# A change to a kernel

A Trainium2 kernel in raw Bass. Each change is traced through the code before it is run; then its result is given, and at the end why.

## The inputs

From the reference program:

~~~python
D_MODEL = 2048
BATCH = 1
SEQ = 256
DEPTH = 1
DEC_BATCH = 8
DEC_SEQ = 1
PAST_LEN = 2048
PAGE_SIZE = 128
CONV_W = 4
SSD_HEAD_DIM = 64
SSD_INNER = D_MODEL // 2
SSD_HEADS = SSD_INNER // SSD_HEAD_DIM
SSD_GROUPS = 2
SSD_HPG = SSD_HEADS // SSD_GROUPS
SSD_STATE = 128
SSD_CHUNK = 128
SSD_CONV_DIM = SSD_INNER + 2 * SSD_GROUPS * SSD_STATE
GDN_DK = 128
GDN_DV = 128
GDN_VDIM = D_MODEL // 2
GDN_HEADS = GDN_VDIM // GDN_DV
GDN_CHUNK = 64
GDN_CONV_DIM = GDN_HEADS * (2 * GDN_DK + GDN_DV)
D_MIX = SSD_INNER + GDN_VDIM
IN_SPLITS = (SSD_INNER, SSD_CONV_DIM, SSD_HEADS, GDN_CONV_DIM, GDN_HEADS, GDN_HEADS, GDN_VDIM)
IN_DIM = SSD_INNER + SSD_CONV_DIM + SSD_HEADS + GDN_CONV_DIM + 2 * GDN_HEADS + GDN_VDIM
PEER_HEADS = 8
PEER_NKEYS = 128
PEER_EXPERTS = PEER_NKEYS * PEER_NKEYS
PEER_DKEY = 256
PEER_TOPK = 16
PEER_BLOCK = 128
EPS = 1e-6
kernel_name = "hymba_ssd_gdn_peer_adaln_step"
~~~

The reference program's inputs, by name, type and shape:

~~~text
x_prompt: float32 [1, 256, 2048]
x_sample: float32 [8, 1, 2048]
c_prompt: float32 [1, 2048]
c_sample: float32 [8, 2048]
state_ssd: float32 [1, 8, 16, 64, 128]
state_ssd_conv: float32 [1, 8, 3, 1536]
state_gdn: float32 [1, 8, 8, 128, 128]
state_gdn_conv: float32 [1, 8, 3, 3072]
w_ada: float32 [1, 2048, 12288]
b_ada: float32 [1, 12288]
norm1_w: float32 [1, 2048]
norm2_w: float32 [1, 2048]
w_in: float32 [1, 2048, 6688]
ssd_conv_w: float32 [1, 4, 1536]
ssd_conv_b: float32 [1, 1536]
ssd_dt_bias: float32 [1, 16]
ssd_A_log: float32 [1, 16]
ssd_D: float32 [1, 16]
ssd_norm_w: float32 [1, 1024]
gdn_conv_w: float32 [1, 4, 3072]
gdn_dt_bias: float32 [1, 8]
gdn_A_log: float32 [1, 8]
gdn_norm_w: float32 [1, 128]
w_out: float32 [1, 2048, 2048]
peer_w_q: float32 [1, 2048, 2048]
peer_sub_keys: float32 [1, 8, 2, 128, 128]
peer_u: float32 [1, 16384, 2048]
peer_v: float32 [1, 16384, 2048]
final_norm_w: float32 [2048]
~~~

## The kernel

This version passes the check below. Parts that the changes do not touch are left out, as marked.

~~~python
from contextlib import ExitStack
import concourse.bass as bass
from concourse import mybir
ALU = mybir.AluOpType
ACT = mybir.ActivationFunctionType
F32 = mybir.dt.float32
F32R = mybir.dt.float32r
BF16 = mybir.dt.bfloat16
U32 = mybir.dt.uint32
SB = 56280
AX = mybir.AxisListType.X
P = 128
D = 2048
KT = D // P
TP, TS = 256, 8
T = TP + TS
NC = 9
CH = 128
HS, HG = 16, 8
CT = 36
TQ, TK, TV, TX, TB, TC = 0, 8, 16, 24, 32, 34
RAW = 3 + TP + 4 * TS
CV = RAW - 3
# ... lines 24 to 26 left out
TILES = ((TP, TS), (0, P), (P, P))
GT = 8
NG = TP // GT
TG = 32
# ... lines 31 to 38 stand in the diff
T_REST = T_ADA2 + 48
T_Q = T_OUT + N_OUT
T_U = T_Q + N_Q
L_OUT = N_CONV + N_GATE
L_Q = L_OUT + N_OUT
L_E = L_Q + N_Q
# ... lines 45 to 68 left out
class Steps:
    def __init__(self, eng, sem):
        self.eng, self.sem, self.base, self.k = eng, sem, 0, 0
    def mark(self, ins):
        ins.then_inc(self.sem, 1)
        self.k += 1
    def settle(self):
        self.eng.wait_ge(self.sem, self.base + self.k)
    def link(self, ins):
        self.mark(ins)
        self.settle()
# ... lines 80 to 82 left out
    def leave(self, count):
        assert self.k == self.per, (self.k, self.per)
        self.base, self.k = self.out + count * self.per, 0
def build(nc, a, o):
    with ExitStack() as ctx:
        sem_of = {}
        def sem(name):
            name = REUSED[name][0] if name in REUSED else name
            if name not in sem_of:
                sem_of[name] = ctx.enter_context(nc.semaphore(name))
            return sem_of[name]
        def past(name):
            return REUSED[name][1]
        ps = ctx.enter_context(nc.psum_tensor("ps", [P, 8, 512], F32))
        left = [0]
        at = (nc.sbuf_base + 31) // 32 * 32
        placed = [0]
        def view(off, *dims, parts=P, of=F32):
            n = 1
            for d in dims:
                n *= d
            assert off + (n if of is not BF16 else n // 2) <= SB, (off, n)
            placed[0] += 1
            v = nc.alloc_sbuf_tensor_at(f"sb{placed[0]}", [parts, n], of, offset=at + 4 * off, align_bytes=8)[:, :]
            if len(dims) == 2:
                v = v.rearrange("p (a b) -> p a b", b=dims[1])
            elif len(dims) == 3:
                v = v.rearrange("p (a b c) -> p a b c", b=dims[1], c=dims[2])
            elif len(dims) == 4:
                v = v.rearrange("p (a b c d) -> p a b c d", b=dims[1], c=dims[2], d=dims[3])
            return v
# ... lines 114 to 136 left out
        hT = take(KT, T)
        mod = take(96, NC)
# ... lines 139 to 154 left out
        n1w, n2w, fnw, bada = pview(16), pview(16), pview(16), pview(96)
        convw = pview(CT * 4)
        convb, dcol, ynw, onw = pview(CT), pview(8), pview(8), pview(1)
        rbias, ralog = pview(1)[0:32], pview(1)[0:32]
# ... lines 159 to 162 left out
        xT = take(KT, T)
# ... lines 164 to 171 left out
        left[0] = tmp_off
        raw, cac = take(4, RAW), take(4, CV)
        cso, csi = take(CT, 9, 3), take(CT, 8, 3)
        left[0] = zg_off
        wsm = take(KT, 32)
        cT = take(KT, NC)
        xbr, abr, polyr, z1r, z2r = (take(T, parts=32) for _ in range(5))
        rbias2 = take(2, parts=32)
        left[0] = br_off
        whi, whi_f = take_r(2, KT, P)
        wlo, _ = take_r(2, KT, P)
        left[0] = tmp_off + 6700
        sgr = take(T, parts=32)
        smp = take(24, parts=32)
# ... lines 186 to 193 left out
        spr, dAr = take(T, parts=32), take(T, parts=32)
        csr = take(TP, parts=32)
        hTl = view(hT_off, KT, T, of=F32R)
# ... lines 197 to 203 stand in the diff
        assert left[0] <= SB, left[0]
        left[0] = hT_off
        xdt, xwf = take(2, 1024), take(2, 1024)
        left[0] = tmp_off
# ... lines 208 to 213 left out
        left[0] = hT_off
        kf, vf, kb, Dm, LT, QK, Tm, Tt = (take(4, 128) for _ in range(8))
        left[0] = tmp_off
# ... lines 217 to 220 left out
        left[0] = tail_off + 1280
# ... lines 222 to 226 left out
        left[0] = hT_off
        gst1 = take(32, 128)
        assert left[0] <= hT_off + KT * T
        left[0] = tmp_off
# ... lines 231 to 237 left out
        left[0] = tmp_off
# ... lines 239 to 248 left out
        left[0] = Aoh_off
# ... lines 250 to 256 left out
        hs = view(Boh_off, D, parts=TS)
        x1t = view(hT_off, 2, D)
        stage = view(xT_off, 128, TG)
        left[0] = cv_off
# ... lines 261 to 282 left out
        left[0] = sqb_off
# ... lines 284 to 291 left out
        left[0] = cand_off
# ... lines 293 to 298 left out
        left[0] = sk_off
# ... lines 300 to 315 left out
        def _(sp):
            landed = [sem(f"w_landed{s}") for s in range(SLOTS)]
            gemm_done = sem("gemm_done")
            lo_ready = sem("lo_ready")
            sp.dma_start(cT, a["condT"]).then_inc(sem("ld_cond"), 16)
            def tiles(src, free, n0, count, t0=0, first=0):
                with sp.Fori(first, count // SLOTS) as i:
                    for s in range(SLOTS):
                        sp.wait_ge(free, i * SLOTS + (n0 + s - SLOTS + 1))
                        sp.dma_start(wring[:, s, :, :], src[i * SLOTS + (t0 + s)]).then_inc(landed[s], 16)
            def four(src, free, n0, t0=0):
                for s in range(SLOTS):
                    sp.wait_ge(free, n0 + s - SLOTS + 1)
                    sp.dma_start(wring[:, s, :, :], src[t0 + s]).then_inc(landed[s], 16)
            for s in range(SLOTS):
                sp.dma_start(wring[:, s, :, :], a["w_ada"][s]).then_inc(landed[s], 16)
                if s == 0:
                    sp.dma_start(cst, a["consts"]).then_inc(sem("ld_const"), 16)
                    sp.dma_start(par, a["params"]).then_inc(sem("ld_par"), 16)
                if s == 1:
                    sp.dma_start(xT, a["xT"]).then_inc(sem("ld_x"), 16)
# ... lines 337 to 347 stand in the diff
            v_rows = a["peer_v"].rearrange("(a b) d -> b a d", b=P)
            def expert(n, src, at):
                sp.wait_ge(lo_ready, n - SLOTS + 1)
                sp.dma_start(wring[:, at % SLOTS, :, :].rearrange("p k n -> p (k n)"), src).then_inc(landed[at % SLOTS], 16)
# ... lines 352 to 356 left out
            for u in range(NE + 3):
# ... lines 358 to 366 left out
                if u == S_ROWS + 5:
                    sp.wait_ge(sem("hs_ready"), 4)
                    sp.dma_start(a["hs_dram"], hs[0:TS]).then_inc(sem("hs_stored"), 16)
# ... lines 370 to 397 left out
            for tb in range(2):
                for half in range(2):
                    sp.wait_ge(sem("y_ready"), 2 * tb + half + 1 + past("y_ready"))
                    sp.dma_start(o["y_p"][tb * P:(tb + 1) * P, half * (D // 2):(half + 1) * (D // 2)],
                                 x2[:, tb, half * (D // 2):(half + 1) * (D // 2)]).then_inc(sem("y_stored"), 16)
# ... lines 403 to 405 left out
        def _(pe):
            landed = [sem(f"w_landed{s}") for s in range(SLOTS)]
            gemm_done = sem("gemm_done")
            sq_n = [0]
            norms = [0]
            def mm(out, l, r, start=True, stop=True):
# ... lines 412 to 420 stand in the diff
                for k in range(KT):
                    last = mm(out, wlo[:, b, k, :], high[:, k, :], False, k == KT - 1)
                last.then_inc(gemm_done, 1)
# ... lines 424 to 436 left out
            def ada_part(s):
                for j in range(4):
                    last = pe.matmul(ps[32 * j:32 * j + 32, 6, :], sT[:, 4 * s + j, :],
                                     wring[:, s, :, :].rearrange("p (k c) n -> p k (c n)", k=4)[:, j, :],
                                     start=s == 0, stop=s == SLOTS - 1, tile_position=(0, 32 * j))
                last.then_inc(gemm_done, 1)
            def ada_turn(n, col):
                pe.wait_ge(sem("ada_sb"), n)
                for j in range(4):
                    last = mm(ps[:, 7, bass.ds(col + j * NC, NC)], adasb[:, j * P:(j + 1) * P], sel)
                last.then_inc(sem("ada_ps"), 1)
            def ada_first(first, last):
                with pe.Fori(first, last) as i:
                    for s in range(SLOTS):
                        pe.wait_ge(landed[s], i * 16 + 16)
                        ada_part(s)
                    ada_turn(i + 1, i * (SLOTS * NC))
# ... lines 454 to 466 stand in the diff
            pe.wait_ge(sem("raw_ready"), 3 * (N_CONV + SLOTS))
            with pe.Fori(0, N_GATE // SLOTS) as i:
                for s in range(SLOTS):
                    pe.wait_ge(sem("zg_ready"), i * SLOTS + s + 1)
                    tile(ps[:, s, 0:T], s % 2, i * SLOTS + (N_CONV + s), h1h, hTl)
                    pe.wait_ge(sem("norm_sqrt"), i * SLOTS + (s + 1))
                    pe.wait_ge(sem("sq_ready"), i * SLOTS + (KT + s + 1))
                    mm(ps[:, 4 + (s + 1) % 2, 0:T], ones, sqb[:, s, :]).then_inc(sem("sq_used"), 1)
            norms[0] += N_GATE
            sq_n[0] += N_GATE
            pe.wait_ge(sem("small_rows"), 1)
# ... lines 478 to 486 left out
            pe.wait_ge(sem("zg_ready"), N_GATE + SLOTS)
            pe.wait_ge(sem("cv_ready"), 2 * CT + 8)
# ... lines 489 to 539 left out
            pe.wait_ge(sem("y_evac"), 24)
            for j in range(4):
                tr(ps[0:8, 0, j * 128:(j + 1) * 128], cv[:, TB + j, TP:T]).then_inc(sem("bc_ps"), 1)
            def ada(i, j):
# ... lines 544 to 550 stand in the diff
            pe.wait_ge(sem("hso_ready"), 2)
            with pe.Fori(0, 4) as i:
                pe.wait_ge(sem("kf_ready"), i * 2 + 2)
                pe.wait_ge(sem("kb_ready"), i + 1)
# ... lines 555 to 574 left out
                for l in range(1, LV):
# ... lines 576 to 588 left out
                    for p in range(4):
                        last = mm(ps[:, 1, p * 128:(p + 1) * 128], Xb[:, p, :], Tt[:, p, :])
                    last.then_inc(sem("tt_ps"), 1)
                    if l % 2:
                        ada(i, (0, 3, 0, 6, 0, 9)[l])
                pe.wait_ge(sem("t_ready"), i * (2 * LV) + 2 * LV)
                pe.wait_ge(sem("rv_ready"), i * 2 + 1)
                for h in range(2):
# ... lines 597 to 603 stand in the diff
                last.then_inc(sem("s_ps"), 1)
                for h in range(2):
                    mm(ps[:, 5, (2 * h) * 128:(2 * h + 1) * 128], VN[:, 2 * h, :], QK[:, 2 * h, :])
                pe.wait_ge(sem("s_ready"), i + 1)
                for h in range(2):
                    last = mm(ps[:, 0, 256 + h * 128:256 + (h + 1) * 128], kf[:, 2 * h + 1, :], S1[:, h, :])
# ... lines 610 to 615 left out
                for h in range(2):
                    out = ps[:, 5, (2 * h + 1) * 128:(2 * h + 2) * 128]
                    mm(out, S1[:, h, :], qg[:, h, :], True, False)
                    last = mm(out, VN[:, 2 * h + 1, :], QK[:, 2 * h + 1, :], False, True)
                last.then_inc(sem("o_ps"), 1)
                for h in range(2):
                    last = mm(ps[:, 1, h * 128:(h + 1) * 128], kd[:, 2 * h + 1, :], VN[:, 2 * h + 1, :])
                last.then_inc(sem("s_ps"), 1)
            def ada_rest(g):
# ... lines 625 to 631 stand in the diff
            norm(4)
            pe.wait_ge(sem("qkp_ready"), 1)
            mm(ps[:, 1, 0:64], ones, qkp).then_inc(sem("qk_ps"), 1)
            pe.wait_ge(sem("kq_ready"), 1)
            pe.wait_ge(sem("ld_gst"), 128)
            for j in range(64):
                if j == 32:
                    ada_rest(1)
                last = mm(ps[:, 2, 2 * j:2 * j + 2], gst[j // 32][:, j % 32, :], kq[:, j, :])
            last.then_inc(sem("skq_ps"), 1)
            pe.wait_ge(sem("vns_ready"), 1)
            tr(ps[0:64, 3, 0:128], vn).then_inc(sem("vrow_ps"), 1)
# ... lines 644 to 650 stand in the diff
                    pe.wait_ge(sem("x1_done"), i * SLOTS + s + 1)
                    tile(ps[:, s, 0:T], s % 2, i * SLOTS + (L_OUT + s), mixh, mixl)
            norm(KT)
            def scores(i, s):
                pe.wait_ge(sem("q_staged"), i * SLOTS + s + 1)
                pe.wait_ge(sem("score_used"), i * SLOTS + s + 1)
                for half in range(2):
# ... lines 658 to 661 left out
            pe.sem_inc(sem("score_ps"), SLOTS)
            pe.wait_ge(sem("ld_sk"), 16)
            pe.wait_ge(sem("norm_sqrt"), norms[0])
            pe.wait_ge(sem("hl_ready"), 8)
# ... lines 666 to 672 left out
            def u_tile(u):
                n, b = L_E + u, u % 2
                pe.wait_ge(sem("hi_ready"), n + 1)
                if u < 2:
                    pe.wait_ge(sem("q_ready"), N_Q + SLOTS)
# ... lines 678 to 682 left out
                pe.wait_ge(sem("lo_ready"), n + 1)
# ... lines 684 to 801 left out
                        pe.wait_ge(sem("lo_ready"), n + 1)
# ... lines 803 to 812 left out
                    pe.wait_ge(sem("lo_ready"), n + 1)
# ... lines 814 to 822 left out
        def _(act):
            gemm_done = sem("gemm_done")
# ... lines 825 to 833 left out
            def root(scale, bias, bank=4):
# ... lines 835 to 837 left out
                if k >= 2:
                    act.wait_ge(sem("norm_free"), k - 1)
# ... lines 840 to 846 left out
            act.sem_inc(sem("raw_ready"), 3 * SLOTS)
            act.sem_inc(sem("zg_ready"), SLOTS)
            act.sem_inc(sem("q_ready"), SLOTS)
            act.sem_inc(sem("cv_ready"), 8)
            act.sem_inc(sem("gdn_free"), 1)
            act.wait_ge(sem("ld_cond"), 16)
            act.wait_ge(sem("s_zero"), 1)
            act.activation(sT[:, :, 0:NC], cT, ACT.Silu).then_inc(sem("cond_ready"), 1)
            def ada_first(first, last):
                with act.Fori(first, last) as i:
                    act.wait_ge(gemm_done, i * SLOTS + SLOTS)
                    act.copy(adasb, ps[:, 6, :]).then_inc(sem("ada_sb"), 1)
            ada_first(0, 4)
            act.wait_ge(sem("ld_const"), 16)
            act.wait_ge(sem("ld_x"), 16)
# ... lines 862 to 876 stand in the diff
                act.wait_ge(sem(f"w_landed{slot}"), lands)
                act.copy(whi[:, slot % 2], wring[:, slot]).then_inc(sem("hi_ready"), 1)
            def high_h(k, dst):
                for j in range(0, KT, 4):
                    act.wait_ge(sem("h_ready"), 4 * k + j // 4 + 1)
                    act.copy(dst[:, j:j + 4, :], hT[:, j:j + 4, :]).then_inc(sem("hth_ready"), 1)
# ... lines 883 to 890 stand in the diff
                    act.wait_ge(gemm_done, i * SLOTS + (T_CONV + s + 1))
                    act.copy(raw[:, s, 3:3 + TP], ps[:, s, 0:TP]).then_inc(sem("raw_ready"), 1)
                    act.copy(samp[:, :, 3], ps[:, s, TP:T]).then_inc(sem("raw_ready"), 1)
                    act.copy(samp[:, :, 0:3], csi[:, i * SLOTS + s, :, :]).then_inc(sem("raw_ready"), 1)
                    act.wait_ge(sem("raw_ready"), i * (3 * SLOTS) + 3 * (SLOTS + s + 1))
                    act.copy(cso[:, i * SLOTS + s, 0, :], raw[:, s, TP:TP + 3]).then_inc(sem("cso_ready"), 1)
                    act.copy(cso[:, i * SLOTS + s, 1:9, :], samp[:, :, 1:4]).then_inc(sem("cso_ready"), 1)
                    high_after(i, s, T_CONV)
                    act.wait_ge(sem("conv_done"), i * SLOTS + s + 1)
                    act.activation(cv[:, i * SLOTS + s, 0:TP], cac[:, s, 0:TP], ACT.Silu,
                                   bias=convb[:, bass.ds(i * SLOTS + s, 1)]).then_inc(sem("cv_ready"), 1)
                    act.activation(cv[:, i * SLOTS + s, TP:T],
                                   cac[:, s, 3 + TP:3 + TP + 29:4],
                                   ACT.Silu, bias=convb[:, bass.ds(i * SLOTS + s, 1)]).then_inc(sem("cv_ready"), 1)
            def gates(i, scale, bias, more=True):
                for s in range(SLOTS):
                    act.wait_ge(sem("sq_used"), i * SLOTS + (KT + s - 3))
                    act.activation(sqb[:, s, :], cv[:, i * SLOTS + s, :], ACT.Square).then_inc(sem("sq_ready"), 1)
                    act.wait_ge(gemm_done, i * SLOTS + (T_GATE + s + 1))
# ... lines 910 to 914 left out
                    act.wait_ge(sem("norm_free"), i * SLOTS + (s + 1))
                    act.activation(nrm[:, (s + 1) % 2, :], ps[:, 4 + (s + 1) % 2, 0:T], ACT.Sqrt, scale=scale,
                                   bias=bias).then_inc(sem("norm_sqrt"), 1)
            act.wait_ge(sem("cv_ready"), 2 * CT + 8)
# ... lines 919 to 925 left out
            act.wait_ge(sem("dA_ready"), 1)
            act.activation(smp[:, 0:8], dAr[:, TP:T], ACT.Exp).then_inc(sem("smp_exp"), 1)
            act.wait_ge(sem("w_sub"), 1)
            act.wait_ge(sem("cso_stored"), 16)
            act.activation(Wt, Wt, ACT.Exp).then_inc(sem("w_exp"), 1)
            act.activation(LE1, BR[:, 0:24, TP - 1], ACT.Exp).then_inc(sem("w_exp"), 1)
            act.activation(nbe, cst2[:, 1, 16:24], ACT.Exp).then_inc(sem("w_exp"), 1)
            act.wait_ge(sem("bt_ps"), 1)
            act.copy(Bt.rearrange("p c n -> p (c n)"), ps[:, 7, :]).then_inc(sem("bt_ready"), 1)
            act.wait_ge(sem("m_sub"), 1)
            act.activation(Mb, Mb, ACT.Exp).then_inc(sem("m_exp"), 1)
            act.wait_ge(sem("h1_ps"), 1)
            act.copy(h1T.rearrange("p (g n) -> p g n", g=2), ps[:, 0:2, :]).then_inc(sem("h1_ready"), 1)
# ... lines 939 to 943 left out
            act.activation(Mb, Mb, ACT.Exp).then_inc(sem("m_exp"), 1)
            act.wait_ge(sem("m_used"), 1)
            act.activation(Mb, BR[:, 0:HS, CH:TP], ACT.Exp).then_inc(sem("m_exp"), 1)
            act.wait_ge(sem("y_ps"), 16)
            act.wait_ge(sem("hf_ps"), 1)
            act.wait_ge(sem("norm_free"), 17)
            act.wait_ge(sem("bc_ps"), 4)
            act.copy(bcs[0:8], ps[0:8, 0, :]).then_inc(sem("bcs_ready"), 1)
            with act.Fori(0, 4) as i:
                act.wait_ge(sem("gdn_free"), i + 1)
                kt = cv[:, bass.ds(i * 2 + TK, 2), 0:TP]
                vt = cv[:, bass.ds(i * 2 + TV, 2), 0:TP]
                act.copy(kf.rearrange("p (h c) t -> p h (c t)", h=2), kt).then_inc(sem("kf_ready"), 1)
                act.copy(vf.rearrange("p (h c) t -> p h (c t)", h=2), vt).then_inc(sem("kf_ready"), 1)
                act.wait_ge(sem("dm_sub"), i + 1)
                act.activation(Dm, Dm, ACT.Exp).then_inc(sem("dm_exp"), 1)
                act.activation(qg, BR[:, bass.ds(i * 2 + 16, 2), CH:TP], ACT.Exp).then_inc(sem("qg_exp"), 1)
# ... lines 961 to 967 stand in the diff
                    if l > 1:
                        act.wait_ge(sem("tt_ps"), i * (LV - 1) + (l - 1))
                    act.copy(Xb.rearrange("p a t -> p (a t)"), ps[:, 0, :]).then_inc(sem("x_ready"), 1)
# ... lines 971 to 978 left out
                act.copy(S1.rearrange("p h t -> p (h t)"), ps[:, 1, 0:256]).then_inc(sem("s_ready"), 1)
                act.wait_ge(sem("vn_ps"), i * 2 + 2)
                act.copy(vn4[:, :, 1, :], ps[:, 0, 0:256].rearrange("p (h t) -> p h t", h=2)
# ... lines 982 to 988 stand in the diff
            for g in range(2):
                squares([cv[:, TX + 4 * g + j, :] for j in range(4)])
                root(1.0 / 512, epsc[:, 0:1])
            ada_rest(1)
            act.wait_ge(sem("vrow_ps"), 1)
            act.copy(vrow, ps[0:64, 3, 0:128]).then_inc(sem("vrow_ready"), 1)
            act.wait_ge(sem("o_ready"), 1)
            for h in range(HG):
                squares([cv[:, TQ + h, :]])
                if h % 4:
# ... lines 999 to 1005 stand in the diff
            act.copy(mixh[:, 8:16], cv[:, TQ:TQ + 8, :]).then_inc(sem("mixh_ready"), 1)
            def high_next(i, s, t0):
                high((s + 1) % SLOTS, i * 16 + (t0 // SLOTS * 16 + 16 + 16 * ((s + 1) // SLOTS)),
                     i * SLOTS + (t0 + s))
            high(0, T_OUT // SLOTS * 16 + 16, None)
            with act.Fori(0, N_OUT // SLOTS) as i:
                for s in range(SLOTS):
                    high_next(i, s, T_OUT)
            act.wait_ge(sem("x1_done"), N_OUT + SLOTS)
# ... lines 1015 to 1018 left out
            with act.Fori(0, N_Q // SLOTS) as i:
                for s in range(SLOTS):
                    high_next(i, s, T_Q)
                    act.wait_ge(gemm_done, i * SLOTS + (T_Q + s + 1))
                    act.wait_ge(sem("score_ps"), i * SLOTS + s + 1)
                    act.copy(qst[:, s, :], ps[:, s, 0:TP]).then_inc(sem("q_staged"), 1)
                    act.copy(qTs[:, bass.ds(i * SLOTS + s, 1), :], ps[:, s:s + 1, TP:T]).then_inc(sem("q_ready"), 1)
            def spread(t):
                act.wait_ge(sem("cv_sub"), t + 1)
                c = cvv if t else cvv_s[0:64]
                act.activation(c, c, ACT.Exp).then_inc(sem("cv_exp"), 1)
            def finish(t):
                t0, n = TILES[t]
                act.wait_ge(sem("tk_ps"), t + 1)
                for j, v in enumerate((i1T, i2T, gT)):
                    act.copy(v[:, t0:t0 + n], ps[:, 7, j * 128:j * 128 + n]).then_inc(sem("tk_ready"), 1)
            def sample_rows(r):
                act.wait_ge(sem("hs_ps"), r + 1 + past("hs_ps"))
                act.copy(hs[:, r * 512:(r + 1) * 512], ps[0:TS, 6, :]).then_inc(sem("hs_ready"), 1)
            def x1_turn(r):
                act.wait_ge(sem("x1t_ps"), r + 1 + past("x1t_ps"))
                act.copy(x1t[:, r // 4, (r % 4) * 512:(r % 4 + 1) * 512], ps[:, 6, :]).then_inc(sem("x1t_ready"), 1)
            def gate_copy(g):
# ... lines 1042 to 1047 left out
                for h in range(2):
                    t0 = g % 4 * GT + 4 * h
                    act.copy(stage[:, :, t0:t0 + 4].rearrange("p a t -> p t a"),
                             ps[:, 2 + 2 * (g % 2) + h, :].rearrange("p (t a) -> p t a", t=4)).then_inc(sem("g_copied"), 1)
            def half(u):
# ... lines 1053 to 1116 left out
        def _(dve):
            gemm_done = sem("gemm_done")
            st = Steps(dve, sem("dve_steps"))
            norms = [0]
            link = st.link
            def tt(out, x, y, op):
                return dve.tensor_tensor(out, x, y, op)
            def ts(out, x, s1, s2, op0, op1=ALU.bypass):
                return dve.tensor_scalar(out, x, s1, s2, op0, op1)
            def stt(out, x, s, y, op0, op1):
                return dve.scalar_tensor_tensor(out=out, in0=x, scalar=s, in1=y, op0=op0, op1=op1)
            def inv_root():
                k = norms[0]
                norms[0] += 1
                dve.wait_ge(sem("norm_sqrt"), k + 1)
                link(dve.reciprocal(nrm[:, k % 2, :], nrm[:, k % 2, :]))
                return nrm[:, k % 2, :]
            def over(v, n, at=1):
                return v.unsqueeze(at).broadcast_to(list(v.shape[:at]) + [n] + list(v.shape[at:]))
            dve.memset(sT[:, :, NC:32], 0.0).then_inc(sem("s_zero"), 1)
            dve.sem_inc(sem("x1_done"), SLOTS)
            dve.memset(raw[:, :, 0:3], 0.0).then_inc(sem("raw_zero"), 1)
            dve.wait_ge(sem("ld_par"), 16)
            dve.wait_ge(sem("ld_const"), 16)
            def modulated(w, sh, sc, k, piece=None):
                link(stt(mod[:, sc:sc + KT, :], mod[:, sc:sc + KT, :], 1.0, over(w, NC, 2), ALU.add, ALU.mult))
                r = inv_root()
                for g in range(0, KT, 4):
                    link(tt(hT[:, g:g + 4], xT[:, g:g + 4], over(r, 4), ALU.mult))
                    for j in range(g, g + 4):
                        st.mark(ts(hT[:, j, 0:TP], hT[:, j, 0:TP], mod[:, sc + j, 0:1], mod[:, sh + j, 0:1],
                                   ALU.mult, ALU.add))
                    hs = hT[:, g:g + 4, TP:T]
                    link(tt(hs, hs, mod[:, sc + g:sc + g + 4, 1:NC], ALU.mult))
                    tt(hs, hs, mod[:, sh + g:sh + g + 4, 1:NC], ALU.add).then_inc(sem("h_ready"), 1)
                    if g and piece:
                        piece(g - 4)
                if piece:
# ... lines 1155 to 1207 stand in the diff
                        low(i * SLOTS + (N_CONV + s + 2), (s + 2) % SLOTS)
                    r = nrm[:, (s + 1) % 2, :]
                    dve.wait_ge(sem("norm_sqrt"), i * SLOTS + (s + 2))
                    link(dve.reciprocal(r, r))
                    v = cv[:, bass.ds(i * SLOTS + s, 1), :]
                    tt(v, v, over(r, 1), ALU.mult).then_inc(sem("norm_free"), 1)
# ... lines 1214 to 1233 left out
            dve.sem_inc(sem("xdt_ready"), 1)
# ... lines 1235 to 1287 left out
            dve.wait_ge(sem("norm_free"), 17)
            with dve.Fori(0, 4) as i:
# ... lines 1290 to 1334 left out
                for l in range(1, LV):
# ... lines 1336 to 1342 left out
                    if l == LV - 1:
                        dve.engine_nop().then_inc(sem("t_ready"), 1)
# ... lines 1345 to 1347 left out
                for h in range(2):
                    last = stt(Rv[:, 2 * h + 1, :], ps[:, 0, 256 + h * 128:256 + (h + 1) * 128],
                               nbe[:, bass.ds(i * 2 + h, 1)], Rv[:, 2 * h + 1, :], ALU.mult, ALU.add)
                    if h == 0:
                        st.mark(last)
                last.then_inc(sem("rv_ready"), 1)
                dve.wait_ge(sem("o_ps"), i + 1)
# ... lines 1355 to 1364 stand in the diff
                    last = stt(S2[:, h, :], S1[:, h, :], LE1[:, bass.ds(i * 2 + (16 + h), 1)],
                               ps[:, 1, h * 128:(h + 1) * 128], ALU.mult, ALU.add)
                    if h == 0:
                        st.mark(last)
                last.then_inc(sem("gdn_free"), 1)
            st.leave(4)
# ... lines 1371 to 1375 left out
            dve.sem_inc(sem("ygate_ready"), 1)
# ... lines 1377 to 1381 left out
            dve.sem_inc(sem("qkp_ready"), 1)
# ... lines 1383 to 1385 left out
            dve.sem_inc(sem("kq_ready"), 1)
            for g in range(2):
# ... lines 1388 to 1394 left out
                last.then_inc(sem("norm_free"), 1)
            dve.wait_ge(sem("norm_free"), norms[0])
            dve.sem_inc(sem("mix_ready"), 1)
# ... lines 1398 to 1405 left out
            dve.sem_inc(sem("vns_ready"), 1)
            link(tt(eight(ksm), skq[:, :, :, 1], eg, ALU.mult))
            link(tt(vsm, vn, ps[:, 1, 0:64], ALU.mult))
            link(tt(qs, eight(ksm), eight(vsm), ALU.add))
            dve.sem_inc(sem("o_ready"), 1)
            for h in range(HG):
                r = inv_root()
                v = cv[:, TQ + h, :]
                stt(v, v, onw[:, 0:1], r, ALU.mult, ALU.mult).then_inc(sem("norm_free"), 1)
# ... lines 1415 to 1429 stand in the diff
                    st.enter(i, 2 * SLOTS)
                    for s in range(SLOTS):
                        n = i * SLOTS + (8 * half + s)
                        low(i * SLOTS + (L_OUT + 8 * half + s + 1), (s + 1) % SLOTS)
                        dve.wait_ge(gemm_done, i * SLOTS + (T_OUT + 8 * half + s + 1))
                        st.mark(stt(xT[:, n, 0:TP], ps[:, s, 0:TP], mod[:, n + G1, 0:1], xT[:, n, 0:TP],
                                    ALU.mult, ALU.add))
                        link(tt(gtmp[:, s, :], ps[:, s, TP:T], mod[:, n + G1, 1:NC], ALU.mult))
                        tt(xT[:, n, TP:T], xT[:, n, TP:T], gtmp[:, s, :], ALU.add).then_inc(sem("x1_done"), 1)
                        if s == 0:
                            dve.wait_ge(sem("ld_gvb"), i * 16 + (32 * half + 16))
                        for p in range(4):
                            pair = gst[half][:, i * 16 + (4 * s + p), :]
                            stt(pair, gvb[:, 4 * s + p, :],
                                cv[:, i * 2 + (TK + 4 * half + s // 2), TP + (4 * s + p) % 8:TP + (4 * s + p) % 8 + 1],
                                pair, ALU.mult, ALU.add).then_inc(sem("gst_ready"), 1)
                st.leave(2)
            dve.wait_ge(sem("x1_done"), N_OUT + SLOTS)
# ... lines 1448 to 1571 left out
            def one_hots(g):
                b, t0 = g % 2, g * GT
# ... lines 1574 to 1739 left out
            def tt(out, x, y, op):
                return pool.tensor_tensor(out, x, y, op)
            def over(v, n, at=1):
                return v.unsqueeze(at).broadcast_to(list(v.shape[:at]) + [n] + list(v.shape[at:]))
# ... lines 1744 to 1753 left out
            pool.wait_ge(sem("cv_ready"), 2 * CT + 8)
# ... lines 1755 to 1932 left out
~~~

## The check

Each version is built for the chip and then run in the instruction-level simulator with its race detector on. The run must end, and the outputs must be finite and agree with the reference within bounds. A version can fail by a data race, a semaphore race, a deadlock, NaN or inf, wrong values, a read of memory that it has not written, or a refusal by the build. The simulator fills memory that was never written with NaN and refuses most reads of bytes that still belong to an earlier tile.

## Change 1, to the kernel above

~~~diff
--- before.py
+++ after.py
@@ -31,8 +31,10 @@
 NE = 128
 GDN_STEPS = 12
 SLOTS = 4
-N_ADA1, N_CONV, N_GATE, N_ADA2, N_OUT, N_Q = 32, CT, 16, 64, 16, 16
-T_CONV = N_ADA1
+N_ADA1, N_CONV, N_GATE, N_OUT, N_Q = 32, CT, 16, 16, 16
+N_FIRST = N_ADA1 + SLOTS
+N_ADA2 = 96 - N_FIRST
+T_CONV = N_FIRST
 T_GATE = T_CONV + N_CONV
 T_ADA2 = T_GATE + N_GATE
 T_OUT = T_ADA2 + N_ADA2
@@ -197,7 +199,7 @@
         mixl = view(left[0], KT, T, of=F32R)
         tail_off = left[0]
         SR = view(left[0], 32, 3, TS)
-        adasb = view(left[0] + 768, 512)
+        adasb = view(SB - 560, 512)
         h1h, h1h_f = take_r(KT, T)
         mixh = view(zg_off, KT, T, of=F32R)
         mixh_f = mixh.bitcast(F32)
@@ -337,11 +339,11 @@
                 if s == 2:
                     sp.dma_start(wsm, a["w_small"]).then_inc(sem("ld_wsm"), 16)
                     sp.dma_start(csi, a["conv_state"]).then_inc(sem("ld_csi"), 16)
-            tiles(a["w_ada"], gemm_done, 0, N_ADA1, first=1)
+            tiles(a["w_ada"], gemm_done, 0, N_FIRST, first=1)
             four(a["w_in"], gemm_done, T_CONV)
             tiles(a["w_in"], lo_ready, 0, N_CONV + N_GATE, first=1)
-            four(a["w_ada"], lo_ready, L_OUT, t0=N_ADA1)
-            tiles(a["w_ada"], gemm_done, T_ADA2, N_ADA2, t0=N_ADA1, first=1)
+            four(a["w_ada"], lo_ready, L_OUT, t0=N_FIRST)
+            tiles(a["w_ada"], gemm_done, T_ADA2, N_ADA2, t0=N_FIRST, first=1)
             four(a["w_out"], gemm_done, T_OUT)
             tiles(a["w_out"], lo_ready, L_OUT, N_OUT, first=1)
             tiles(a["w_q"], lo_ready, L_Q, N_Q)
@@ -412,9 +414,11 @@
                 return pe.matmul(out, l, r, start=start, stop=stop)
             def tr(out, in_):
                 return pe.transpose(out, in_, ident[0:in_.shape[0], 0:in_.shape[0]])
-            def tile(out, b, n, high, low):
+            def tile(out, b, n, high, low, groups=None):
                 pe.wait_ge(sem("hi_ready"), n + 1)
                 for k in range(KT):
+                    if groups is not None and k % 4 == 0:
+                        pe.wait_ge(sem("hl_ready"), groups + k // 4 + 1)
                     mm(out, whi[:, b, k, :], high[:, k, :], k == 0, False)
                     mm(out, whi[:, b, k, :], low[:, k, :], False, False)
                 pe.wait_ge(sem("lo_ready"), n + 1)
@@ -454,13 +458,19 @@
             ada_first(0, 4)
             norm(KT)
             ada_first(4, N_ADA1 // SLOTS)
-            pe.wait_ge(sem("h_ready"), 4)
             pe.wait_ge(sem("ld_wsm"), 16)
-            for k in range(KT):
-                last = mm(ps[0:32, 6, 0:T], wsm[:, k, :], hT[:, k, :], k == 0, k == KT - 1)
+            for g in range(SLOTS):
+                pe.wait_ge(landed[g], N_ADA1 // SLOTS * 16 + 16)
+                ada_part(g)
+                pe.wait_ge(sem("h_ready"), g + 1)
+                for k in range(4 * g, 4 * g + 4):
+                    last = mm(ps[0:32, 5, 0:T], wsm[:, k, :], hT[:, k, :], k == 0, k == KT - 1)
             last.then_inc(sem("small_done"), 1)
-            pe.wait_ge(sem("hl_ready"), 4)
-            with pe.Fori(0, N_CONV // SLOTS) as i:
+            ada_turn(N_FIRST // SLOTS, N_ADA1 * NC)
+            for s in range(SLOTS):
+                pe.wait_ge(sem("raw_ready"), 3 * (s + 1))
+                tile(ps[:, s, 0:T], s % 2, s, h1h, hTl, groups=None if s else 0)
+            with pe.Fori(1, N_CONV // SLOTS) as i:
                 for s in range(SLOTS):
                     pe.wait_ge(sem("raw_ready"), i * (3 * SLOTS) + 3 * (s + 1))
                     tile(ps[:, s, 0:T], s % 2, i * SLOTS + s, h1h, hTl)
@@ -544,7 +554,7 @@
                 s, n = j % SLOTS, j // SLOTS
                 pe.wait_ge(landed[s], i * 48 + (T_ADA2 // SLOTS * 16 + 16 * n + 16))
                 if s == 0 and n:
-                    ada_turn(i * 3 + (N_ADA1 // SLOTS + n), (n - 1) * (SLOTS * NC))
+                    ada_turn(i * 3 + (N_FIRST // SLOTS + n), (n - 1) * (SLOTS * NC))
                 ada_part(s)
             pe.wait_ge(sem("bcs_ready"), 1)
             pe.wait_ge(sem("y_evac"), 24)
@@ -597,7 +607,7 @@
                     last = mm(ps[:, 0, h * 128:(h + 1) * 128], Tt[:, 2 * h, :], Rv[:, 2 * h, :])
                 last.then_inc(sem("vn_ps"), 1)
                 ada(i, 11)
-                ada_turn(i * 3 + (N_ADA1 // SLOTS + 3), 2 * SLOTS * NC)
+                ada_turn(i * 3 + (N_FIRST // SLOTS + 3), 2 * SLOTS * NC)
                 pe.wait_ge(sem("vn_ready"), i * 2 + 1)
                 for h in range(2):
                     last = mm(ps[:, 1, h * 128:(h + 1) * 128], kd[:, 2 * h, :], VN[:, 2 * h, :])
@@ -625,7 +635,7 @@
                 for s in range(SLOTS):
                     pe.wait_ge(landed[s], 16 * (T_REST // SLOTS + g + 1))
                     ada_part(s)
-                ada_turn((T_REST - T_ADA2 + N_ADA1) // SLOTS + g + 1, g * SLOTS * NC)
+                ada_turn((T_REST - T_ADA2 + N_FIRST) // SLOTS + g + 1, g * SLOTS * NC)
             pe.wait_ge(sem("gdn_free"), 5)
             ada_rest(0)
             norm(4)
@@ -644,7 +654,8 @@
             for half in range(2):
                 for h in range(4):
                     norm(1)
-                ada_rest(2 + half)
+                if half:
+                    ada_rest(2)
             pe.wait_ge(sem("mixl_ready"), 2)
             with pe.Fori(0, N_OUT // SLOTS) as i:
                 for s in range(SLOTS):
@@ -862,15 +873,6 @@
             squares([xT[:, k, :] for k in range(KT)])
             root(1.0 / D, epsc[:, 0:1])
             ada_first(4, N_ADA1 // SLOTS)
-            act.wait_ge(sem("small_done"), 1)
-            act.wait_ge(sem("abs_ready"), 1)
-            act.activation(sgr, ps[0:32, 6, 0:T], ACT.Sigmoid).then_inc(sem("sg_ready"), 1)
-            act.wait_ge(sem("ld_par"), 16)
-            act.activation(rbias2[:, 0:1], ralog, ACT.Exp).then_inc(sem("sg_ready"), 1)
-            act.wait_ge(sem("abs_ready"), 1)
-            act.activation(abr, abr, ACT.Exp, scale=-1.0).then_inc(sem("exp_ready"), 1)
-            act.wait_ge(sem("ld_csi"), 16)
-            act.wait_ge(sem("raw_zero"), 1)
             def high(slot, lands, done):
                 if done is not None:
                     act.wait_ge(gemm_done, done)
@@ -883,8 +885,19 @@
             def high_after(i, s, t0):
                 high((s + 2) % SLOTS, i * 16 + (t0 // SLOTS * 16 + 16 + 16 * ((s + 2) // SLOTS)), None)
             high_h(0, h1h)
+            act.wait_ge(gemm_done, N_FIRST)
+            act.wait_ge(sem("ada_ps"), N_ADA1 // SLOTS)
+            act.copy(adasb, ps[:, 6, :]).then_inc(sem("ada_sb"), 1)
             for s in range(2):
                 high(s, T_CONV // SLOTS * 16 + 16, None)
+            act.wait_ge(sem("small_done"), 1)
+            act.activation(sgr, ps[0:32, 5, 0:T], ACT.Sigmoid).then_inc(sem("sg_ready"), 1)
+            act.wait_ge(sem("ld_par"), 16)
+            act.activation(rbias2[:, 0:1], ralog, ACT.Exp).then_inc(sem("sg_ready"), 1)
+            act.wait_ge(sem("abs_ready"), 1)
+            act.activation(abr, abr, ACT.Exp, scale=-1.0).then_inc(sem("exp_ready"), 1)
+            act.wait_ge(sem("ld_csi"), 16)
+            act.wait_ge(sem("raw_zero"), 1)
             with act.Fori(0, N_CONV // SLOTS) as i:
                 for s in range(SLOTS):
                     samp = raw[:, s, 3 + TP:RAW].rearrange("p (b w) -> p b w", w=4)
@@ -961,7 +974,7 @@
                 def ada_copy(n):
                     act.wait_ge(gemm_done, i * 12 + (T_ADA2 + 4 * n))
                     if n > 1:
-                        act.wait_ge(sem("ada_ps"), i * 3 + (N_ADA1 // SLOTS + n - 1))
+                        act.wait_ge(sem("ada_ps"), i * 3 + (N_FIRST // SLOTS + n - 1))
                     act.copy(adasb, ps[:, 6, :]).then_inc(sem("ada_sb"), 1)
                 for l in range(1, LV):
                     act.wait_ge(sem("x_ps"), i * LV + (l + 1))
@@ -982,7 +995,7 @@
                          ).then_inc(sem("vn_ready"), 1)
             def ada_rest(g):
                 act.wait_ge(gemm_done, T_REST + SLOTS * (g + 1))
-                act.wait_ge(sem("ada_ps"), (T_REST - T_ADA2 + N_ADA1) // SLOTS + g)
+                act.wait_ge(sem("ada_ps"), (T_REST - T_ADA2 + N_FIRST) // SLOTS + g)
                 act.copy(adasb, ps[:, 6, :]).then_inc(sem("ada_sb"), 1)
             ada_rest(0)
             act.wait_ge(sem("ygate_ready"), 1)
@@ -999,7 +1012,8 @@
                     root(1.0 / P, epsc[:, 0:1])
                 if h % 4 == 3:
                     root(1.0 / P, epsc[:, 0:1])
-                    ada_rest(2 + h // 4)
+                if h == 7:
+                    ada_rest(2)
             act.wait_ge(sem("mix_ready"), 1)
             act.copy(mixh[:, 0:8], cv[:, TX:TX + 8, :]).then_inc(sem("mixh_ready"), 1)
             act.wait_ge(sem("mix_ready"), 2)
@@ -1155,53 +1169,82 @@
                     piece(KT - 4)
                 dve.wait_ge(sem("h_ready"), 4 * k + 4)
                 dve.engine_nop().then_inc(sem("norm_free"), 1)
+            r = inv_root()
+            for g in range(0, KT, 4):
+                st.mark(tt(hT[:, g:g + 4], xT[:, g:g + 4], over(r, 4), ALU.mult))
+            st.settle()
+            dve.engine_nop().then_inc(sem("norm_free"), 1)
             dve.wait_ge(sem("ada_ps"), N_ADA1 // SLOTS)
             link(tt(mod[:, 0:32, :], ps[:, 7, 0:32 * NC].rearrange("p (n c) -> p n c", c=NC),
                     over(bada[:, 0:32], NC, 2), ALU.add))
-            modulated(n1w, 0, 16, 0)
-            dve.wait_ge(sem("small_done"), 1)
-            link(ts(xbr, ps[0:32, 6, 0:T], rbias, None, ALU.add))
-            stt(abr, xbr, -1.0, xbr, ALU.mult, ALU.max).then_inc(sem("abs_ready"), 1)
-            dve.wait_ge(sem("exp_ready"), 1)
-            link(ts(z1r, abr, 2.0, None, ALU.add))
-            link(dve.reciprocal(z1r, z1r))
-            link(tt(z1r, z1r, abr, ALU.mult))
-            link(tt(z2r, z1r, z1r, ALU.mult))
-            link(ts(polyr, z2r, 1.0 / 17, None, ALU.mult))
-            for c in (15, 13, 11, 9, 7, 5, 3):
-                link(stt(polyr, polyr, 1.0 / c, z2r, ALU.add, ALU.mult))
-            link(stt(polyr, polyr, 1.0, z1r, ALU.add, ALU.mult))
-            link(ts(polyr, polyr, 2.0, None, ALU.mult))
-            link(stt(spr, xbr, 0.0, polyr, ALU.max, ALU.add))
-            dve.wait_ge(sem("sg_ready"), 2)
-            link(ts(dAr, spr, rbias2[:, 0:1], -1.0, ALU.mult, ALU.mult))
-            link(dve.tensor_copy(smp[:, 8:16], spr[:, TP:T]))
-            dve.tensor_copy(smp[:, 16:24], sgr[:, TP:T]).then_inc(sem("small_rows"), 1)
-            dve.wait_ge(sem("small_rows"), 1)
-            dve.sem_inc(sem("dA_ready"), 1)
+            link(stt(mod[:, 16:32, :], mod[:, 16:32, :], 1.0, over(n1w, NC, 2), ALU.add, ALU.mult))
+            st.mark(tt(hT[:, :, TP:T], hT[:, :, TP:T], mod[:, 16:32, 1:NC], ALU.mult))
+            for g in range(0, KT, 4):
+                for j in range(g, g + 4):
+                    st.mark(ts(hT[:, j, 0:TP], hT[:, j, 0:TP], mod[:, 16 + j, 0:1], mod[:, j, 0:1], ALU.mult, ALU.add))
+                st.settle()
+                hs = hT[:, g:g + 4, TP:T]
+                tt(hs, hs, mod[:, g:g + 4, 1:NC], ALU.add).then_inc(sem("h_ready"), 1)
             def low(n, slot):
                 dve.wait_ge(sem("hi_ready"), n + 1)
                 tt(wlo[:, slot % 2], wring[:, slot], whi_f[:, slot % 2], ALU.subtract).then_inc(sem("lo_ready"), 1)
             def low_h(k, high, to, j):
                 dve.wait_ge(sem("hth_ready"), 4 * k + j // 4 + 1)
                 tt(to[:, j:j + 4, :], hT[:, j:j + 4, :], high[:, j:j + 4, :], ALU.subtract).then_inc(sem("hl_ready"), 1)
+            dve.wait_ge(sem("small_done"), 1)
+            link(ts(xbr, ps[0:32, 5, 0:T], rbias, None, ALU.add))
+            stt(abr, xbr, -1.0, xbr, ALU.mult, ALU.max).then_inc(sem("abs_ready"), 1)
             for j in range(0, KT, 4):
                 low_h(0, h1h_f, hTl, j)
             low(0, 0)
             low(1, 1)
-            with dve.Fori(0, N_CONV // SLOTS) as i:
+            def softplus(part):
+                if part == 0:
+                    dve.wait_ge(sem("exp_ready"), 1)
+                    link(ts(z1r, abr, 2.0, None, ALU.add))
+                    link(dve.reciprocal(z1r, z1r))
+                elif part == 1:
+                    link(tt(z1r, z1r, abr, ALU.mult))
+                    link(tt(z2r, z1r, z1r, ALU.mult))
+                    link(ts(polyr, z2r, 1.0 / 17, None, ALU.mult))
+                    for c in (15, 13):
+                        link(stt(polyr, polyr, 1.0 / c, z2r, ALU.add, ALU.mult))
+                elif part == 2:
+                    for c in (11, 9, 7, 5, 3):
+                        link(stt(polyr, polyr, 1.0 / c, z2r, ALU.add, ALU.mult))
+                else:
+                    link(stt(polyr, polyr, 1.0, z1r, ALU.add, ALU.mult))
+                    link(ts(polyr, polyr, 2.0, None, ALU.mult))
+                    link(stt(spr, xbr, 0.0, polyr, ALU.max, ALU.add))
+                    dve.wait_ge(sem("sg_ready"), 2)
+                    link(ts(dAr, spr, rbias2[:, 0:1], -1.0, ALU.mult, ALU.mult))
+                    link(dve.tensor_copy(smp[:, 8:16], spr[:, TP:T]))
+                    dve.tensor_copy(smp[:, 16:24], sgr[:, TP:T]).then_inc(sem("small_rows"), 1)
+                    dve.wait_ge(sem("small_rows"), 1)
+                    dve.sem_inc(sem("dA_ready"), 1)
+            def convolve(i, s):
+                w = lambda j: convw[:, bass.ds(i * (4 * SLOTS) + (4 * s + j), 1)]
+                dve.wait_ge(sem("raw_ready"), i * (3 * SLOTS) + 3 * (SLOTS + s + 1))
+                dve.wait_ge(sem("cv_ready"), i * (2 * SLOTS) + 2 * (s + 1))
+                link(ts(cac[:, s, :], raw[:, s, 0:CV], w(0), None, ALU.mult))
+                for j in (1, 2):
+                    link(stt(cac[:, s, :], raw[:, s, j:j + CV], w(j), cac[:, s, :], ALU.mult, ALU.add))
+                stt(cac[:, s, :], raw[:, s, 3:3 + CV], w(3), cac[:, s, :], ALU.mult, ALU.add
+                    ).then_inc(sem("conv_done"), 1)
+                low(i * SLOTS + (s + 2), (s + 2) % SLOTS)
+            softplus(0)
+            for s in range(SLOTS):
+                convolve(0, s)
+                if s < 3:
+                    softplus(s + 1)
+            dve.wait_ge(sem("ada_ps"), N_FIRST // SLOTS)
+            link(tt(mod[:, N_ADA1:N_FIRST, :], ps[:, 7, N_ADA1 * NC:N_FIRST * NC].rearrange("p (n c) -> p n c", c=NC),
+                    over(bada[:, N_ADA1:N_FIRST], NC, 2), ALU.add))
+            with dve.Fori(0, N_CONV // SLOTS - 1) as i:
                 st.enter(i, 3 * SLOTS)
                 for s in range(SLOTS):
-                    w = lambda j: convw[:, bass.ds(i * (4 * SLOTS) + (4 * s + j), 1)]
-                    dve.wait_ge(sem("raw_ready"), i * (3 * SLOTS) + 3 * (SLOTS + s + 1))
-                    dve.wait_ge(sem("cv_ready"), i * (2 * SLOTS) + 2 * (s + 1))
-                    link(ts(cac[:, s, :], raw[:, s, 0:CV], w(0), None, ALU.mult))
-                    for j in (1, 2):
-                        link(stt(cac[:, s, :], raw[:, s, j:j + CV], w(j), cac[:, s, :], ALU.mult, ALU.add))
-                    stt(cac[:, s, :], raw[:, s, 3:3 + CV], w(3), cac[:, s, :], ALU.mult, ALU.add
-                        ).then_inc(sem("conv_done"), 1)
-                    low(i * SLOTS + (s + 2), (s + 2) % SLOTS)
-            st.leave(N_CONV // SLOTS)
+                    convolve(i + 1, s)
+            st.leave(N_CONV // SLOTS - 1)
             def gates(i, more=True):
                 for s in range(SLOTS):
                     if s < 2 or more:
@@ -1355,10 +1398,10 @@
                 link(dve.tensor_copy(cv[:, bass.ds(i * 2 + TQ, 2), 0:TP],
                                      ps[:, 5, :].rearrange("p (h t) -> p h t", h=2)))
                 sample_sum(1)
-                dve.wait_ge(sem("ada_ps"), i * 3 + (N_ADA1 // SLOTS + 3))
-                st.mark(tt(mod[:, bass.ds(i * 12 + 32, 12), :],
+                dve.wait_ge(sem("ada_ps"), i * 3 + (N_FIRST // SLOTS + 3))
+                st.mark(tt(mod[:, bass.ds(i * 12 + N_FIRST, 12), :],
                            ps[:, 7, 0:12 * NC].rearrange("p (n c) -> p n c", c=NC),
-                           over(bada[:, bass.ds(i * 12 + 32, 12)], NC, 2), ALU.add))
+                           over(bada[:, bass.ds(i * 12 + N_FIRST, 12)], NC, 2), ALU.add))
                 dve.wait_ge(sem("s_ps"), i * 2 + 2)
                 dve.wait_ge(sem("s2_free"), i + 1)
                 for h in range(2):
@@ -1415,15 +1458,15 @@
             dve.wait_ge(sem("norm_free"), norms[0])
             tt(cv[:, TQ:TQ + 8, :], cv[:, TQ:TQ + 8, :], zg[:, 8:16, :], ALU.mult).then_inc(sem("mix_ready"), 1)
             dve.wait_ge(sem("gst_scaled"), 2)
-            dve.wait_ge(sem("ada_ps"), (N_ADA1 + N_ADA2) // SLOTS)
+            dve.wait_ge(sem("ada_ps"), (N_FIRST + N_ADA2) // SLOTS)
             for j, t in enumerate((TX, TQ)):
                 dve.wait_ge(sem("mixh_ready"), j + 1)
                 tt(mixl[:, 8 * j:8 * j + 8], cv[:, t:t + 8, :], mixh_f[:, 8 * j:8 * j + 8], ALU.subtract
                    ).then_inc(sem("mixl_ready"), 1)
             low(L_OUT, 0)
-            dve.wait_ge(sem("ada_ps"), (N_ADA1 + N_ADA2) // SLOTS)
-            link(tt(mod[:, 80:96, :], ps[:, 7, 0:16 * NC].rearrange("p (n c) -> p n c", c=NC),
-                    over(bada[:, 80:96], NC, 2), ALU.add))
+            dve.wait_ge(sem("ada_ps"), (N_FIRST + N_ADA2) // SLOTS)
+            link(tt(mod[:, 84:96, :], ps[:, 7, 0:12 * NC].rearrange("p (n c) -> p n c", c=NC),
+                    over(bada[:, 84:96], NC, 2), ALU.add))
             G1 = 32
             for half in range(2):
                 with dve.Fori(0, 2) as i:
~~~

### Trace

1. The diff, in order.
 - Constants: N_FIRST = 36, N_ADA2 = 60, T_CONV = 36, T_GATE = 72, T_ADA2 = 88, T_REST = 136. T_OUT stays 148.
 - `adasb` moves to words SB-560 to SB-48.
 - SP: the `tiles` and `four` counts, `w_landed*`, `gemm_done`, `lo_ready`.
 - PE: `tile` gains `groups`. A ninth ada round is interleaved with the small product, which moves from bank 6 to bank 5. The first conv round is peeled, and turn numbers use N_FIRST.
 - PE and ACT: one `ada_rest` fewer.
 - ACT: the sigmoid/exp block moves after `high`, reads bank 5, and loses one `abs_ready` wait.
 - DVE: `hT` scaling is split, softplus is interleaved with conv round 0, the conv loop is peeled, and `mod` slices are 32:36, 36:84 and 84:96.

2. SP ring. `tiles(a["w_ada"], gemm_done, 0, 36, first=1)` runs i = 1..8. The first wait is 4+0-3 = 1 and the last is 32+3-3 = 32, with sources 4..35. `four(w_in, gemm_done, 36)` waits 33..36, which the ninth round's `ada_part` calls supply. The second ada stream starts with sources 36..39 behind `lo_ready` 49..52. Then i = 1..14 loads 40..95, with a last wait of 56+88+3-3 = 144. `four(w_out, gemm_done, 148)` waits 145..148. All 96 tiles are loaded once.

3. Landing counts. The ninth round waits 8*16+16 = 144 and conv high waits 9*16+16 = 160. GDN with i = 0, n = 0 waits 22*16+16 = 368, matching 22 earlier rounds. `ada_rest(0)` waits 16*(34+1) = 560. The output stage's high wait is 37*16+16 = 608. Each refill waits until its slot was consumed, so two DMAs never share one count.

4. Ada turns. `ada_first` makes 8 and `ada_turn(9, 288)` makes the ninth. GDN turns are 3i+10..3i+12, so i = 3 ends at 21. The rest makes (136-88+36)/4 + g+1 = 22, 23, 24. DVE waits 96/4 = 24 and reads 12*NC columns, which g = 0..2 wrote at 0, 36 and 72. `mod` 0:32, 32:36, 36:84 and 84:96 cover 96 rows. ACT enters `ada_rest(2)` at h == 7 after the last root, and PE enters it after eight norms, so the partners match.

5. Is `adasb` rewritten too early, or bank 6 overwritten while it is read? ACT waits `ada_ps` 8 before the ninth copy, which covers PE's reads. PE's round 9 starts after `ada_turn(8)`, which waited `ada_sb` 8, so the eighth copy of bank 6 is done. The old `adasb` lay inside the range that `h1h` takes from `left[0]`, and the ninth copy now comes while `h1h` is live, so the move has a reason. The allocations that reach the top of SB are left out, so freedom of SB-560 is not decided by printed lines.

6. Bank 7. DVE reads columns 0:288 after `ada_ps` 8 and links that read before any `h_ready`. PE's ninth turn comes after its wait for `h_ready` 4, so that pair is ordered. DVE reads 288:324 after `ada_ps` 9.

7. hT. The four `r` products are settled, then `norm_free` rises. The `mod` scale is linked. The sample multiply over `hT[:, :, TP:T]` is marked and is covered by the first group's `st.settle()`. Each group's add carries `h_ready`, so PE's `h_ready` g+1 covers that group. `hTl` aliases `hT`: does `low_h` overwrite data that the small product reads? `dve.wait_ge(sem("small_done"), 1)` now stands before `low_h`. ACT's read is covered by `hth_ready`. The peeled `tile` waits `hl_ready` 1..4 by k-group; `hl_ready` follows `hth_ready`, so the high part is ready too.

8. Bank 5 for the small product. PE interleaves groups in banks 6 and 5; `first_mm` clears bits only in its own bank, so neither loses its sum. The next PE writer of bank 5 is the gate norm with s = 0. ACT has passed the sigmoid before its gate squares, and DVE's `xbr` read precedes every `lo_ready`. PE against the two readers is ordered.

9. The two readers against each other. DVE: `wait_ge(small_done, 1)`, then `ts(xbr, ps[0:32, 5, 0:T], ...)`, then the `stt` that increments `abs_ready`. ACT: `wait_ge(small_done, 1)`, then `activation(sgr, ps[0:32, 5, 0:T], ACT.Sigmoid)`. The removed block had `wait_ge(sem("abs_ready"), 1)` before the sigmoid, and a second one before the exp of `abr`; only the second survives. Does anything else put ACT behind DVE's read?
 - `h_ready` 4 comes from DVE before that read.
 - `gemm_done` 36, `ada_ps` 8 and `w_landed` 160 descend from PE and SP work, none of it after `ts(xbr)`.
 - In the other direction, DVE's `ts` waits only for PE.
 No edge either way.

10. Weight of that pair. Both touch bank 5, partitions 0 to 31, one quadrant. The Trainium skill's PSUM page says that ScalarE and VectorE reading one bank × quadrant together raise `PSUM_COLLISION`, and that the colliding reads mostly return wrong data. So a read-read pair counts. ACT has the `adasb` copy and two large `high` copies before the sigmoid, so in time DVE probably reads first. That is timing, not a semaphore edge.

11. Softplus and conv. DVE issues `low(0,0)` and `low(1,1)` before waiting `exp_ready`. ACT does `high(0)` and `high(1)`, then sigmoid and exp, needing `abs_ready`, which came earlier. No cycle. `softplus(3)` needs `sg_ready` 2, already raised. `convolve(0, s)` waits `raw_ready` 12+3(s+1) and `cv_ready` 2(s+1) ≤ 8, the preload. Looped i = 0..7 calls `convolve(i+1, s)`: 3 links times 4 is 12, matching `st.enter(i, 12)`, and `leave` gets 8. The last raw wait is 96+24 = 120 = 12 + 9*12. PE's `Fori(1, 9)` starts at `raw_ready` 12+3.

12. Softplus scratch in the `zg` region, behind `wsm` and `cT`, ends at 512+144+1320+2 = 1978 words. It is finished in conv round 0, and `zg` is written only from `gemm_done` 73, which needs lows issued later on DVE. It is safe. `sgr` at `tmp_off`+6700 lies past `csi`, which ends near 4152.

13. Weighing. The counts, ring, turns and aliases trace clean. One place lost its order: the ACT and DVE reads of bank 5 after `small_done`. A detector that judges by semaphore order should report a PSUM bank conflict there. One that judges only real overlap, or ignores reads against reads, could let it through, since ACT arrives late. The forecast is a data race on that bank, with real room for a pass.

Verdict before the run: it fails with a data race (chance of passing: 45 in 100).

### Result

The version failed with a data race.

~~~text
PsumBankConflict: PSUM bank conflict (core 0): Activation READ(ps) and the earlier DVE READ(ps) both use PSUM bank 5, partitions 0-31, and nothing orders them: the earlier instruction is DVE instruction #32 and engine Activation is only synchronized with DVE instructions through #31.
Prior Instruction I-10941 : DVE TensorScalarPtr wait:S[small_done]>=1 out=[dt.float32@sb18_66_set:[[264, 32], [1, 264]]] in=[dt.float32@ps_set+2560:[[4096, 32], [1, 264]], dt.float32@sb5_53_set+341:[[343, 32], [1, 1]]] op0=AluOpType.add reverse0=False op1=AluOpType.bypass reverse1=False apply_transpose=False is_tensor_scalar_addr=False is_scalar_tensor_tensor=False is_tensor_tensor_scan=False negate_second_output=False  update:S[dve_steps]++1
Current Instruction I-8765 : ACT Activation wait:S[small_done]>=1 out=[dt.float32@sb26_74_set:[[264, 32], [1, 264]]] in=[dt.float32@ps_set+2560:[[4096, 32], [1, 264]], 0, 1, 0] func=ActivationFunctionType.Sigmoid  update:S[sg_ready]++1
~~~

## Trying a fix

Step 9 found it: the current `Activation` read is the sigmoid on `sgr`, the earlier DVE #32 is `ts(xbr, ...)`, both in bank 5, partitions 0-31, with ACT synchronized only through #31. The change dropped the `abs_ready` wait before the sigmoid. It returns there, since the surviving wait comes later.

~~~diff
--- before.py
+++ after.py
@@ -892,4 +892,5 @@
                 high(s, T_CONV // SLOTS * 16 + 16, None)
             act.wait_ge(sem("small_done"), 1)
+            act.wait_ge(sem("abs_ready"), 1)
             act.activation(sgr, ps[0:32, 5, 0:T], ACT.Sigmoid).then_inc(sem("sg_ready"), 1)
             act.wait_ge(sem("ld_par"), 16)
~~~

`link` settles the `ts` read before DVE issues the `stt` that raises `abs_ready`, so the wait puts the sigmoid after that read. DVE reaches the `stt` needing only `small_done` and work already supplied; its waits for `hth_ready`, `hi_ready`, `exp_ready` and `sg_ready` that could depend on ACT come later or are already met, so no cycle forms. No count changes. The remaining risk is a second fault hidden behind this one, chiefly the new place of `adasb` among left-out allocations. Chance of passing: 88 in 100.

The patched version passed the check.

The patched version passed, so the restored `abs_ready` wait is enough for the checker. The patch cures the fault: it orders ACT's read of bank 5 behind DVE's, and it was not run on a chip. The rest of the change stays. It gives up only the freedom of the sigmoid, and of the exp of `ralog` behind it, to start before `abs_ready`. The second `abs_ready` wait, before the exp of `abr`, now adds no order.

## Why change 1 failed

The deciding rule is in the message and on the Trainium skill's PSUM page: accesses by two engines to one bank and quadrant need an order, reads against reads included.

In the kernel before the change, the first of ACT's two `abs_ready` waits gave the pair that order, then in bank 6.

On a chip an overlap would raise `PSUM_COLLISION` and mostly spoil the reads. Whether the two ever overlap was not run.

The trace in hindsight. The forecast was right, and by the true cause. Step 9 decided it, by listing what ACT waits for and finding nothing that follows DVE's read. Step 10 supplied the read-against-read rule. Both hold.

The result settles step 13's doubt: the checker judges by order and counts two reads. Step 5 left the new `adasb` place to unprinted allocations; the patched version keeps it and passes. Step 10's remark that DVE "probably reads first" is an estimate of timing.

To carry over. When a block that reads PSUM is moved and a wait before it disappears, check whether that wait was the only order against another engine reading the same bank and quadrant; a shared wait on the matmul's semaphore does not order the two readers.
